# A change to a kernel

A Trainium2 kernel in raw Bass. Each change is traced through the code before it is run; then its result is given, and at the end why.

## The inputs

From the reference program:

~~~python
D_MODEL = 1024
BATCH = 1
SEQ = 512
DEPTH = 2
MEM_LEN = 256
D_FF = ((8 * D_MODEL // 3 + 255) // 256) * 256
D_MIX = D_MODEL
W_A = 3 * D_MIX // 8
W_B = 3 * D_MIX // 8
W_C = D_MIX - W_A - W_B
RG_BLOCK = 64
RG_HEADS = W_A // RG_BLOCK
RG_CONV_K = 4
RG_C = 8.0
GLA_HEADS = 4
GLA_DV = W_B // GLA_HEADS
GLA_DK = GLA_DV // 2
GLA_RANK = 16
GLA_TAU = 16.0
GLA_CHUNK = 64
CONV_K = 31
CONV_GROUPS = 4
XA_HEADS = 4
XA_HEAD_DIM = D_MODEL // XA_HEADS
ALPHA = (2.0 * DEPTH) ** 0.25
BETA = (8.0 * DEPTH) ** -0.25
EPS = 1e-5
SPLIT_SIZES = (W_A, W_A, GLA_HEADS * GLA_DK, GLA_HEADS * GLA_DK, W_B, W_B, GLA_RANK, 2 * W_C)
N_IN_COLS = 2 * W_A + 2 * GLA_HEADS * GLA_DK + 2 * W_B + GLA_RANK + 2 * W_C
kernel_name = "hybrid_rglru_gla_conformer_deepnorm"
~~~

The reference program's inputs, by name, type and shape:

~~~text
x: float32 [1, 512, 1024]
mem: float32 [1, 256, 1024]
ffn1_w_in: float32 [2, 1024, 5632]
ffn1_w_out: float32 [2, 2816, 1024]
ln1_g: float32 [2, 1024]
ln1_b: float32 [2, 1024]
mix_w_in: float32 [2, 1024, 2448]
rg_conv_w: float32 [2, 4, 384]
rg_conv_b: float32 [2, 384]
rg_w_r: float32 [2, 6, 64, 64]
rg_b_r: float32 [2, 384]
rg_w_i: float32 [2, 6, 64, 64]
rg_b_i: float32 [2, 384]
rg_lambda: float32 [2, 384]
gla_w_gate: float32 [2, 16, 192]
gla_b_gate: float32 [2, 192]
gla_norm_g: float32 [2, 96]
cv_dw_w: float32 [2, 31, 256]
cv_dw_b: float32 [2, 256]
cv_gn_g: float32 [2, 256]
cv_gn_b: float32 [2, 256]
mix_w_out: float32 [2, 1024, 1024]
ln2_g: float32 [2, 1024]
ln2_b: float32 [2, 1024]
xa_w_q: float32 [2, 1024, 1024]
xa_w_kv: float32 [2, 1024, 2048]
xa_w_o: float32 [2, 1024, 1024]
ln3_g: float32 [2, 1024]
ln3_b: float32 [2, 1024]
ffn2_w_in: float32 [2, 1024, 5632]
ffn2_w_out: float32 [2, 2816, 1024]
ln4_g: float32 [2, 1024]
ln4_b: float32 [2, 1024]
~~~

## The kernel

This version passes the check below. Parts that the changes do not touch are left out, as marked.

~~~python
import concourse.bass as bass
from concourse import mybir
from contextlib import ExitStack
F32 = mybir.dt.float32
F32R = mybir.dt.float32r
U32 = mybir.dt.uint32
ALU = mybir.AluOpType
ACT = mybir.ActivationFunctionType
AX = mybir.AxisListType
LAYERS = 2
SEQ = 512
D = 1024
MEM = 256
D_FF = 2816
P = 128
KT = D // P
FT = D_FF // P
TT = SEQ // P
ALPHA = (2.0 * LAYERS) ** 0.25
EPS = 1e-5
W_A, W_B, W_C = 384, 384, 256
AT, CT = W_A // P, W_C // P
RG_K, CONV_K = 4, 31
HEADS, DK, DV, RANK, CHUNK = 4, 48, 96, 16, 64
NCHUNK = SEQ // CHUNK
LR_ROW = DV
DVT = 3
MIXK = AT + HEADS + CT
# ... lines 29 to 47 stand in the diff
    return (layer * SLOTS + s) % SPLIT
HALF = SEQ // 2
HALVES = (slice(0, HALF), slice(HALF, SEQ))
BY_HALVES = (True, False, True, True)
# ... lines 52 to 63 left out
def x_count(layer, n, k, h=0):
# ... lines 65 to 81 left out
NC_ = 897
MIX_STEPS = [("xa", 0, 0, None), ("xa", 1, 1, None), ("xa", 2, 0, ("xa", 0)),
             ("cg", 0, 1, ("xa", 1)), ("ca", 0, 2, None), ("k", 0, 0, ("xa", 2)),
             ("k", 1, 1, ("cg", 0)), ("q", 0, 0, ("k", 0)), ("q", 1, 1, ("k", 1)),
# ... lines 86 to 98 stand in the diff
        return 3
    return HEADS if s - S_MIX in [MIX_SLOT["g", j] for j in range(DVT)] else 1
def raw_count(n):
    return 16 * sum(pieces(i % SLOTS) for i in range(n % RAW, n + 1, RAW))
# ... lines 103 to 106 left out
EV = {e: n + 1 for n, e in enumerate(EVAC)}
MIX_ORDER = [("r", 0), ("r", 1), ("r", 2), ("h", 0), ("h", 1), ("h", 2), ("h", 3),
             ("c", 0), ("c", 1)]
MIXED = [("r", 0), ("r", 1), ("r", 2), ("h", 0), ("h", 1), ("h", 2), ("c", 0), ("c", 1)]
# ... lines 111 to 113 left out
U_SPACE = 1088
SHIFT = U_SPACE + KT * MEM - 6 * SEQ
U_BANK = (6, 7, 4, 5)
def hybrid_decoder(nc, x_in, mem_in, consts_in, vecs_in, mats_in, w_in1, w_out1, w_in2, w_out2,
                   w_mix, w_v, w_mixout, w_kv, w_q, w_o, out):
    ctx = ExitStack()
    with ctx:
        def sb(name, shape, dt=F32):
            return ctx.enter_context(nc.sbuf_tensor(name, shape, dt))
        def sem(name):
            return ctx.enter_context(nc.semaphore(name))
        x = sb("x", [P, KT, SEQ])
        act_hi = sb("act_hi", [P, KT, SEQ], F32R)
        act_lo = sb("act_lo", [P, KT, SEQ], F32R)
        raw = sb("raw", [P, RAW, UNITS * P])
        w_hi = sb("w_hi", [P, SPLIT, UNITS * P], F32R)
        w_lo = sb("w_lo", [P, SPLIT, UNITS * P], F32R)
# ... lines 131 to 140 left out
        with ExitStack() as part:
            h_hi = part.enter_context(nc.sbuf_tensor("h_hi", [P, FT, SEQ], F32R))
            h_lo = part.enter_context(nc.sbuf_tensor("h_lo", [P, FT, SEQ], F32R))
        with ExitStack() as part:
            tmp = part.enter_context(nc.sbuf_tensor("tmp", [P, 2 * FT * SEQ], F32))
        def overlay(name, at, shape):
            with ExitStack() as part:
                part.enter_context(nc.sbuf_tensor("before_" + name, [P, at], F32))
                return part.enter_context(nc.sbuf_tensor(name, shape, F32R))
# ... lines 150 to 159 left out
        region_end = ctx.enter_context(nc.sbuf_tensor("region", [P, 2 * FT * SEQ], F32))
        psum = ctx.enter_context(nc.psum_tensor("psum", [P, 8, SEQ], F32))
# ... lines 162 to 166 left out
        def bank(b, rows=P, cols=SEQ):
            return psum[0:rows, b, 0:cols]
# ... lines 169 to 188 left out
        mem_raw = tmp[:, U_SPACE:U_SPACE + KT * MEM].rearrange("p (k m) -> p k m", k=KT)
# ... lines 190 to 217 left out
        def mixed_tile(k):
            kind, i = MIXED[k]
            return {"r": XC, "c": CC, "h": OO}[kind][i]
        consts_loaded = sem("consts_loaded")
        x_loaded = [sem(f"x_loaded{part}") for part in range(4)]
        vectors_loaded, mem_loaded = sem("vectors_loaded"), sem("mem_loaded")
        raw_loaded = [sem(f"raw_loaded{j}") for j in range(RAW)]
        w_hi_made = sem("w_hi_made")
        slot_split = sem("slot_split")
        slot_multiplied = sem("slot_multiplied")
# ... lines 228 to 230 left out
        gate_silu = sem("gate_silu")
        h_made = sem("h_made")
        h_split = sem("h_split")
# ... lines 234 to 239 left out
        half_done = sem("half_done")
# ... lines 241 to 249 left out
        rg_scanned = sem("rg_scanned")
# ... lines 251 to 282 left out
        def _(sp):
            def begin(layer, s):
                n = layer * SLOTS + s
                if n >= RAW:
                    sp.wait_ge(slot_split, n - RAW + 1)
                return raw[:, n % RAW, 0:slot_width(s)], raw_loaded[n % RAW]
            def rows(dram, n):
                return dram[bass.ds(n, 1)].rearrange("a p n -> (a p) n")
            def by_tile(t):
                return t.rearrange("p (k c) -> p k c", c=P)
            def load(dram, layer, s, i, per_layer):
                to, loaded = begin(layer, s)
                sp.dma_start(to, rows(dram, layer * per_layer + i)).then_inc(loaded, 16)
# ... lines 296 to 301 stand in the diff
                to, loaded = begin(layer, s)
                to, key, low = by_tile(to), by_tile(mix_tile(layer, "k", 0)), by_tile(
                    mix_tile(layer, "g", 0))
                sp.dma_start(to[:, :, 0:DK], key[:, :, 0:DK]).then_inc(loaded, 16)
                sp.dma_start(to[:, :, CHUNK:P], key[:, :, CHUNK:P]).then_inc(loaded, 16)
                sp.dma_start(to[:, :, DK:CHUNK],
                             low[:, :, LR_ROW:LR_ROW + RANK]).then_inc(loaded, 16)
            def head_gates(layer, s, j):
                to, loaded = begin(layer, s)
                for h in range(HEADS):
                    sp.dma_start(by_tile(to)[:, :, h * 32:(h + 1) * 32],
                                 by_tile(mix_tile(layer, "g", h))[:, :, j * 32:(j + 1) * 32]
                                 ).then_inc(loaded, 16)
            def mixed_weights(layer, s, m):
                to, loaded = begin(layer, s)
                src = rows(w_mixout, layer * KT + m)
                sp.dma_start(to[:, 0:AT * P], src[:, 0:AT * P]).then_inc(loaded, 16)
                for h in range(HEADS):
                    sp.dma_start(by_tile(to[h * 32:(h + 1) * 32, AT * P:(AT + DVT) * P]),
                                 src[0:DV, (AT + h) * P:(AT + h + 1) * P].rearrange(
                                     "(j i) c -> i j c", j=DVT)).then_inc(loaded, 16)
                sp.dma_start(to[:, (AT + DVT) * P:MIXT * P],
# ... lines 324 to 338 stand in the diff
                        head_gates(layer, S_MIX + s, i)
                    else:
                        load(w_mix, layer, S_MIX + s, MIX_AT[kind, i], len(MIX_TILES))
                stage(w_kv, layer, S_K, 8, 16)
                for m in range(KT):
                    mixed_weights(layer, S_MIXOUT + m, m)
                stage(w_kv, layer, S_V, 8, 16, 8)
# ... lines 346 to 352 stand in the diff
                    sp.dma_start(out[:, k:k + 2, HALVES[h]],
                                 x[:, k:k + 2, HALVES[h]]).then_inc(out_stored, 16)
            sp.wait_ge(out_stored, 128)
        @block.gpsimd
        def _(pool):
            def split(layer, s):
                n = layer * SLOTS + s
                pool.wait_ge(w_hi_made, n + 1)
                width = slot_width(s)
                nc.gpsimd.tensor_tensor(w_lo[:, n % SPLIT, 0:width], raw[:, n % RAW, 0:width],
                                        w_hi[:, n % SPLIT, 0:width].bitcast(F32),
                                        ALU.subtract).then_inc(slot_split, 1)
            def split_first_x():
                for k in range(KT):
                    pool.wait_ge(x_hi_made, k + 1)
                    nc.gpsimd.tensor_tensor(act_lo[:, k, :], x[:, k, :],
                                            act_hi[:, k, :].bitcast(F32),
                                            ALU.subtract).then_inc(x_split, 1)
            def split_x(layer, n, h, k):
                cols = HALVES[h]
                pool.wait_ge(x_hi_made, x_count(layer, n, k + 1, h))
                nc.gpsimd.tensor_tensor(act_lo[:, k:k + 2, cols], x[:, k:k + 2, cols],
                                        act_hi[:, k:k + 2, cols].bitcast(F32),
# ... lines 376 to 386 stand in the diff
            for layer in range(0, LAYERS):
                if layer == 0:
                    slots(layer, 0, 2)
# ... lines 390 to 398 stand in the diff
                    nc.gpsimd.tensor_tensor(act_lo[:, k, :], mixed_tile(k),
                                            act_hi[:, k, :].bitcast(F32),
# ... lines 401 to 407 stand in the diff
                nc.tensor.matmul(o, a_hi, b_hi, start=start, stop=False)
                nc.tensor.matmul(o, a_hi, b_lo, start=False, stop=False)
                return nc.tensor.matmul(o, a_lo, b_hi, start=False, stop=stop)
            def weight(r, u):
                return w_hi[:, r, u * P:(u + 1) * P], w_lo[:, r, u * P:(u + 1) * P]
            def act(k):
                return act_hi[:, k, :], act_lo[:, k, :]
            def hi_ready(layer, s):
                pe.wait_ge(w_hi_made, layer * SLOTS + s + 1)
            def slot_ready(layer, s):
                pe.wait_ge(slot_split, layer * SLOTS + s + 1)
            def tile_of(layer, s, o, operand, n, start=True, stop=True, hi_arrived=None,
                        lo_arrived=None):
                r = ring(layer, s)
                hi_ready(layer, s)
                for k in range(n):
                    hi = weight(r, k)[0]
                    b_hi, b_lo = operand(k)
                    if hi_arrived:
                        hi_arrived(k)
                    nc.tensor.matmul(o, hi, b_hi, start=start and k == 0, stop=False)
                    if lo_arrived:
                        lo_arrived(k)
                    nc.tensor.matmul(o, hi, b_lo, start=False, stop=False)
                slot_ready(layer, s)
                for k in range(n):
                    last = nc.tensor.matmul(o, weight(r, k)[1], operand(k)[0],
                                            start=False, stop=stop and k == n - 1)
                last.then_inc(slot_multiplied, 1)
            def tokens_of(layer, s, n, outs, a_hi, a_lo, width, k0, summed=None):
                r = ring(layer, s)
                hi_ready(layer, s)
                for u in range(n):
                    for t, o in enumerate(outs):
                        for a in (a_hi, a_lo):
                            nc.tensor.matmul(o, a[:, k0 + u, t * P:(t + 1) * P],
                                             w_hi[:, r, u * width:(u + 1) * width],
                                             start=k0 + u == 0 and a is a_hi, stop=False)
                slot_ready(layer, s)
                for t, o in enumerate(outs):
                    for u in range(n):
                        last = nc.tensor.matmul(o, a_hi[:, k0 + u, t * P:(t + 1) * P],
                                                w_lo[:, r, u * width:(u + 1) * width],
                                                start=False, stop=k0 + u == KT - 1)
                    if summed and t < len(outs) - 1:
                        last.then_inc(summed, 1)
                last.then_inc(slot_multiplied, 1)
            def first_pair(layer, s, n, hi_arrived, lo_arrived, act=act):
                slot_ready(layer, s)
                slot_ready(layer, s + 1)
                for k in range(n):
                    hi_arrived(k)
                    b_hi, b_lo = act(k)
                    for j in range(2):
                        for part in range(2):
                            nc.tensor.matmul(bank(j), weight(ring(layer, s + j), k)[part], b_hi,
                                             start=k == 0 and part == 0, stop=False)
                    lo_arrived(k)
                    for j in range(2):
                        last = nc.tensor.matmul(bank(j), weight(ring(layer, s + j), k)[0], b_lo,
                                                start=False, stop=k == n - 1)
                        if k == n - 1:
                            last.then_inc(slot_multiplied, 1)
# ... lines 471 to 476 left out
            def first_pair_by_halves(layer, s, x_layer, n):
                def hi_by_hi(g, k, cols, start=False):
                    nc.tensor.matmul(psum[:, g, cols], weight(ring(layer, s + g), k)[0],
                                     act_hi[:, k, cols],
                                     start=start, stop=False)
                def lo_by_hi(g, k, cols):
                    nc.tensor.matmul(psum[:, g, cols], weight(ring(layer, s + g), k)[1],
                                     act_hi[:, k, cols],
                                     start=False, stop=False)
                def hi_by_lo(g, k, cols, stop=False):
                    return nc.tensor.matmul(psum[:, g, cols], weight(ring(layer, s + g), k)[0],
                                            act_lo[:, k, cols],
                                            start=False, stop=stop)
                def x_hi(h, k):
                    pe.wait_ge(x_hi_made, x_count(x_layer, n, k + 1, h))
                def x_lo(h, k):
                    pe.wait_ge(x_split, x_count(x_layer, n, k + 1, h))
                a, b = HALVES
                hi_ready(layer, s)
                for k in range(0, 4, 2):
# ... lines 497 to 499 left out
                    slot_ready(layer, s)
                    for u in range(k, k + 2):
                        lo_by_hi(0, u, a)
                stats_rest(x_layer, n, 1)
                hi_ready(layer, s + 1)
# ... lines 505 to 517 left out
                slot_ready(layer, s + 1)
# ... lines 519 to 541 left out
                hi_by_lo(0, KT - 1, b, stop=True).then_inc(slot_multiplied, 1)
# ... lines 543 to 546 left out
                last.then_inc(slot_multiplied, 1)
            def column_means(o, sources, cols, start, stop):
                for source in sources:
                    last = nc.tensor.matmul(o, average, source[:, cols],
                                            start=start and source is sources[0],
                                            stop=stop and source is sources[-1])
# ... lines 553 to 569 left out
            def ffn(layer, f, n):
                base = layer * (2 * FT) + f * FT
                def pair(i):
                    s = S_IN[f] + 2 * i
                    if i >= 2:
                        pe.wait_ge(gate_silu, base + i - 1)
                        pe.wait_ge(h_made, base + i - 1)
                    for g in range(2):
                        tile_of(layer, s + g, bank(2 * (i % 2) + g), act, KT)
                if f == 0 and layer == 0:
                    first_pair(layer, S_IN[f], KT, *first_x())
                elif f == 0:
                    first_pair_by_halves(layer, S_IN[f], layer - 1, 3)
                else:
                    first_pair_by_halves(layer, S_IN[f], layer, 2)
# ... lines 585 to 631 stand in the diff
                for m in range(m0, m1):
                    if m >= 2:
                        pe.wait_ge(z_added, z_count(layer, n, m - 2))
                    tile_of(layer, s0 + m, bank(m % 2), act, units)
            def mixer(layer):
                E = layer * EVACS
                def project(kind, i):
                    free = BANK_FREE[kind, i]
                    if free:
                        pe.wait_ge(evac, E + EV[free])
                    if kind == "ca":
                        pe.wait_ge(xc_ready, layer * AT + AT)
                    tile_of(layer, S_MIX + MIX_SLOT[kind, i], bank(MIX_BANK[kind, i]), act, KT)
# ... lines 645 to 656 left out
                        last = nc.tensor.matmul(
                            bank(6 + g), mats[0:CHUNK, (2 * AT + g) * P:][:, 0:P],
                            KK[0][0:CHUNK, :], start=True, stop=True)
                    last.then_inc(gla_gate_ready, 1)
# ... lines 661 to 670 stand in the diff
                    for t in range(TT):
                        for g in range(2):
                            last = nc.tensor.transpose(
                                psum[:, 6 + t // 2,
# ... lines 675 to 738 left out
                def memory_key(m):
# ... lines 740 to 745 left out
                    tile_of(layer, S_K + m, bank((m + 1) % 2, P, MEM),
                            lambda k: (mem_hi[:, k, :], mem_lo[:, k, :]), KT)
                first_pair_by_halves(layer, S_MIX, layer, 0)
# ... lines 749 to 793 left out
                tile_of(layer, S_MIXOUT, bank(0), act, MIXT,
                        hi_arrived=lambda k: pe.wait_ge(mixed_hi, layer * MIXT + k + 1),
                        lo_arrived=mixed_lo)
                out_rest(layer, S_MIXOUT, 1, MIXT, act, 1, KT)
            def attention(layer):
                def memory_values(half, s):
                    tokens_of(layer, S_V + 4 * half + s, 2,
                              [bank(V_BANK[half] + m) for m in range(2)],
# ... lines 802 to 811 left out
                def q_tile(m):
                    if m >= 2:
                        pe.wait_ge(q_split, layer * KT + m - 1)
                    if m == 0:
                        pe.wait_ge(kv_read, layer * 12 + 11)
                        tile_of(layer, S_Q, bank(0), act, KT, True, True, *x_arrived(layer, 1))
# ... lines 818 to 820 left out
                    tile_of(layer, S_Q + m, bank(m % 2), act, KT)
# ... lines 822 to 873 left out
                first_pair(layer, S_AO, KT, context_arrived,
                           lambda k: pe.wait_ge(ctx_split, layer * KT + k + 1), ctx_operand)
                out_rest(layer, S_AO, 2, KT, ctx_operand, 2, KT - 2)
                def half_hi(m, o, cols):
                    for k in range(KT):
                        w = weight(ring(layer, S_AO + m), k)[0]
                        nc.tensor.matmul(o, w, q_hi[:, k, cols], start=k == 0, stop=False)
                        nc.tensor.matmul(o, w, q_lo[:, k, cols], start=False, stop=False)
                def half_lo(m, o, cols):
                    for k in range(KT):
                        last = nc.tensor.matmul(o, weight(ring(layer, S_AO + m), k)[1],
# ... lines 885 to 888 left out
                for m in range(KT - 2, KT):
                    pe.wait_ge(z_added, z_count(layer, 2, m - 2))
                    hi_ready(layer, S_AO + m)
                    half_hi(m, psum[:, m % 2, a], a)
                    slot_ready(layer, S_AO + m)
                    half_lo(m, psum[:, m % 2, a], a).then_inc(half_done, 1)
# ... lines 895 to 897 left out
                half_lo(KT - 2, psum[:, 2, b], b).then_inc(slot_multiplied, 1)
                stats_first(layer, 2, 1)
                half_hi(KT - 1, psum[:, 3, b], b)
                half_lo(KT - 1, psum[:, 3, b], b).then_inc(slot_multiplied, 1)
# ... lines 902 to 907 left out
        def _(act):
            A = nc.scalar.activation
            def vec(c, rows=P):
                return vecs[0:rows, c:c + 1]
            for part in range(4):
                act.dma_start(x[:, 2 * part:2 * part + 2, :],
                              x_in[:, 2 * part:2 * part + 2, :]).then_inc(x_loaded[part], 16)
            act.dma_start(consts[:, :], consts_in).then_inc(consts_loaded, 16)
# ... lines 916 to 928 stand in the diff
            w_hi_of(1)
# ... lines 930 to 935 stand in the diff
                    act.wait_ge(z_summed, sum_count(layer, n, m - 2))
                A(zsq(m)[:, cols], x[:, m, cols], ACT.Square).then_inc(z_squared, 1)
            def root_table():
                A(small[:, 46:47], small[:, 47:48], ACT.Abs_reciprocal_sqrt)
# ... lines 940 to 952 left out
            def scaled(layer, n, k):
                affine(layer, n, k, slice(0, SEQ))
                act.drain()
                A(act_hi[:, k, :], x[:, k, :], ACT.Copy).then_inc(x_hi_made, 1)
            def scaled_pair(layer, n, h, k):
# ... lines 958 to 961 left out
                    last.then_inc(x_finished, 2)
                    return
                act.drain()
                A(act_hi[:, k:k + 2, cols], x[:, k:k + 2, cols], ACT.Copy).then_inc(x_hi_made, 2)
# ... lines 966 to 982 stand in the diff
                s0 = layer * SLOTS + S_IN[f]
                for i in range(FT):
                    w_hi_of(s0 + 2 * i + SPLIT)
                    if i >= 2:
                        act.wait_ge(h_made, base + i - 1)
                    A(work[:, i % 2, :], bank(2 * (i % 2)), ACT.Silu).then_inc(gate_silu, 1)
                    w_hi_of(s0 + 2 * i + 1 + SPLIT)
                    if f == 0 and i in (4, 5):
                        decay_rates(layer, i - 4)
# ... lines 992 to 1002 stand in the diff
                def l(n):
                    return lam[:, n * AT:(n + 1) * AT]
                if part == 0:
                    act.wait_ge(vectors_loaded, (layer + 1) * VECTOR_LOADS * 16)
# ... lines 1007 to 1015 left out
            def mixer(layer):
                def read(kind, i):
                    step(layer, S_MIX + MIX_SLOT[kind, i])
                    return bank(MIX_BANK[kind, i])
                def l(n):
                    return lam[:, n * AT:(n + 1) * AT]
                def rg_sigmoids(t):
                    for g, (dst, c) in enumerate(((RR, V_BR), (II, V_BI))):
# ... lines 1024 to 1048 left out
                def memory_key(m):
                    step(layer, S_K + m)
                    A(k_st[:, m, :], bank((m + 1) % 2, P, MEM), ACT.Copy).then_inc(kv_read, 1)
                def hi(k):
                    kind, i = MIXED[k]
                    if kind == "r":
                        act.wait_ge(rg_mixed, layer * AT + i + 1)
                    if kind == "h":
                        act.wait_ge(head_mixed, layer * DVT + i + 1)
                    A(act_hi[:, k, :], mixed_tile(k), ACT.Copy).then_inc(mixed_hi, 1)
                for t in range(AT):
                    A(xa_pad[:, t, RG_K - 1:], read("xa", t), ACT.Copy).then_inc(evac, 1)
                A(CC[0], read("cg", 0), ACT.Sigmoid).then_inc(evac, 1)
                step(layer, S_MIX + MIX_SLOT["ca", 0])
                rg_sigmoids(0)
                rg_sigmoids(1)
                A(KK[0], read("k", 0), ACT.Copy).then_inc(evac, 1)
# ... lines 1066 to 1072 left out
                A(KK[1], read("k", 1), ACT.Copy).then_inc(evac, 1)
# ... lines 1074 to 1083 left out
                A(QQ[0], read("q", 0), ACT.Copy).then_inc(evac, 1)
                for t in range(AT):
                    A(RR[t], TH[t], ACT.Sqrt).then_inc(rg_factors, 1)
                for g in range(2):
                    act.wait_ge(gla_cum, layer * 2 + g + 1)
                    A(EB[g], bank(6 + g), ACT.Exp, scale=1 / 16)
                    A(KI[g], bank(6 + g), ACT.Exp, scale=-1 / 16)
                    if g:
                        A(QQ[1], read("q", 1), ACT.Copy).then_inc(evac, 1)
# ... lines 1093 to 1099 stand in the diff
                A(GG[0], read("g", 0), ACT.Silu).then_inc(evac, 1)
                act.wait_ge(ktok_ready, layer + 1)
                A(k_tok[:, :, :].rearrange("p t e -> p (t e)"),
                  psum[:, 6:8, :].rearrange("p b s -> p (b s)"), ACT.Copy).then_inc(ktok_read, 1)
                A(GG[1], read("g", 1), ACT.Silu).then_inc(evac, 1)
                act.wait_ge(gla_qk, layer * 2 + 2)
                A(GG[2], read("g", 2), ACT.Silu).then_inc(evac, 1)
                act.wait_ge(score_ready, layer * 2 + 2)
                act.wait_ge(mem_loaded, layer * 16 + 16)
                A(mem_hi, mem_raw, ACT.Copy).then_inc(mem_hi_made, 1)
                act.wait_ge(rg_scanned, layer * AT + AT)
# ... lines 1111 to 1140 left out
                for m in range(KT):
                    step(layer, S_MIXOUT + m)
                    square(layer, 1, m, m, slice(0, SEQ))
            def attention(layer):
                step(layer, S_V)
                step(layer, S_V + 1)
                square_of_mean(layer, 1, 0)
                root(layer, 1, 0)
                for k in range(KT):
                    if k in (0, 1, 3, 5):
                        step(layer, S_V + 2 + (k + 1) // 2)
                    scaled(layer, 1, k)
                    if k == 4:
                        for m in range(2):
                            A(v_st[:, m, 0:SEQ], bank(V_BANK[0] + m), ACT.Copy).then_inc(kv_read, 1)
                step(layer, S_V + 6)
                act.wait_ge(v_summed, layer * 2 + 2)
                A(v_st[:, 0, SEQ:], bank(V_BANK[1]), ACT.Copy).then_inc(kv_read, 1)
                step(layer, S_V + 7)
                A(v_st[:, 1, SEQ:], bank(V_BANK[1] + 1), ACT.Copy).then_inc(kv_read, 1)
                act.wait_ge(kv_split, layer * 2 + 2)
                def q_tile(m):
                    step(layer, S_Q + m)
                    A(q_hi[:, m, :], bank(m % 2), ACT.Copy).then_inc(q_hi_made, 1)
# ... lines 1165 to 1175 left out
                def turned(h):
# ... lines 1177 to 1179 left out
                    A(pT_hi[:, :, :], psum[:, 4:6, :], ACT.Copy).then_inc(pT_hi_made, 1)
                def context(h):
                    for e in range(2):
                        act.wait_ge(ctx_ready, layer * KT + 2 * h + e + 1)
                        A(q_hi[:, 2 * h + e, :], bank(6 + e), ACT.Copy).then_inc(ctx_hi_made, 1)
# ... lines 1185 to 1199 left out
                for m in range(KT - 2):
                    step(layer, S_AO + m)
# ... lines 1202 to 1207 left out
                scaled_by_halves(layer, 2, layer * SLOTS + S_IN[1], square_b)
# ... lines 1209 to 1229 left out
        def _(dve):
# ... lines 1231 to 1240 left out
            def vec(c, rows=P):
                return vecs[0:rows, c:c + 1]
            def done(layer, s):
                dve.wait_ge(slot_multiplied, layer * SLOTS + s + 1)
            def residual(layer, n, s0, per_tile, alpha, between=None):
                dve.drain()
                V.memset(work[:, 0:2, :], 0.0)
                for m in range(WHOLE[n]):
                    if between and m in between:
                        between[m]()
                    done(layer, s0 + (m + 1) * per_tile - 1)
                    V.scalar_tensor_tensor(x[:, m, :], x[:, m, :], alpha, bank(m % 2), ALU.mult,
                                           ALU.add).then_inc(z_added, 1)
                    if m == KT - 1:
                        return
                    dve.drain()
                    V.tensor_tensor(zsum, zsum, x[:, m, :], ALU.add)
                    dve.wait_ge(z_squared, z_count(layer, n, m))
                    V.tensor_tensor(zsqsum, zsqsum, zsq(m), ALU.add).then_inc(z_summed, 1)
# ... lines 1260 to 1315 left out
            def ffn(layer, f, n):
                base = layer * (2 * FT) + f * FT
                for i in range(FT):
                    h, hi, lo = work[:, 2 + i % 2, :], h_hi[:, i, :], h_lo[:, i, :]
                    done(layer, S_IN[f] + 2 * i + 1)
                    dve.wait_ge(gate_silu, base + i + 1)
                    V.tensor_tensor(h, work[:, i % 2, :], bank(2 * (i % 2) + 1),
                                    ALU.mult).then_inc(h_made, 1)
                    dve.drain()
                    V.tensor_copy(hi, h)
                    dve.drain()
# ... lines 1327 to 1338 stand in the diff
                def l(n):
                    return lam[:, n * AT:(n + 1) * AT]
                dve.wait_ge(lam_log, layer + 1)
                V.tensor_scalar(l(4), l(1), 2.0, None, ALU.add)
# ... lines 1343 to 1363 left out
            def mixer(layer):
# ... lines 1365 to 1379 left out
                def gated_input(t):
                    done(layer, S_MIX + MIX_SLOT["ca", t])
# ... lines 1382 to 1397 left out
                def scanned(t):
# ... lines 1399 to 1406 left out
                    V.tensor_tensor_scan(XC[t], TH[t], RR[t], 0.0, ALU.mult,
                                         ALU.add).then_inc(rg_scanned, 1)
# ... lines 1409 to 1460 left out
                def split_memory():
                    dve.wait_ge(mem_hi_made, layer + 1)
                    V.tensor_tensor(mem_lo, mem_raw, mem_hi.bitcast(F32),
# ... lines 1464 to 1516 left out
                for k in range(AT, MIXT):
                    dve.wait_ge(mixed_hi, layer * MIXT + k + 1)
                    V.tensor_tensor(act_lo[:, k, :], mixed_tile(k), act_hi[:, k, :].bitcast(F32),
# ... lines 1520 to 1527 left out
                residual(layer, 1, S_MIXOUT, 1, ALPHA, {3: keys_hi, 5: keys_lo})
            def attention(layer):
                norm(layer, 1, EPS)
                for k in range(KT):
                    dve.wait_ge(x_hi_made, x_count(layer, 1, k))
                    V.tensor_tensor(act_lo[:, k, :], x[:, k, :], act_hi[:, k, :].bitcast(F32),
# ... lines 1534 to 1582 left out
                residual(layer, 2, S_AO, 1, ALPHA)
                for m in range(KT - 2, KT):
                    dve.wait_ge(half_done, layer * HALF_TILES + HALF_BASE[2] + m - KT + 3)
                    half_added(m, m % 2, HALVES[0], ALPHA)
                def added_b():
                    for m in range(KT - 2, KT):
                        done(layer, S_AO + m)
                        half_added(m, m - KT + 4, HALVES[1], ALPHA)
# ... lines 1591 to 1596 left out
def kernel(**inputs):
# ... lines 1598 to 1601 left out
    L = LAYERS
# ... lines 1603 to 1607 left out
    def ffn_in(w):
        w = w.reshape(L, KT, P, 2, FT, P).transpose(0, 4, 3, 2, 1, 5)
        return np.ascontiguousarray(w).reshape(L * 2 * FT, P, KT * P)
    def ffn_out(w):
        w = w.reshape(L, 2, FT // 2, P, KT, P).transpose(0, 4, 1, 3, 2, 5)
        return np.ascontiguousarray(w).reshape(L * 2 * KT, P, FT // 2 * P)
# ... lines 1614 to 1628 left out
    w_mix = tiles(np.concatenate([parts[n][:, :, i * P:(i + 1) * P] for n, i, _, _ in MIX_TILES], 2))
    w_v = np.ascontiguousarray(v.reshape(L, 2, 4, P, W_B).transpose(0, 1, 3, 2, 4)).reshape(
        L * 2, P, 4 * W_B)
    mo = np.zeros((L, MIXK * P, D), f32)
    src = a["mix_w_out"]
    for n, (kind, i) in enumerate(MIX_ORDER):
        rows, at = {"r": (P, i * P), "h": (DV, W_A + i * DV), "c": (P, W_A + W_B + i * P)}[kind]
        mo[:, n * P:n * P + rows] = src[:, at:at + rows]
# ... lines 1637 to 1658 left out
    for g_, n in enumerate(("rg_w_r", "rg_w_i")):
# ... lines 1660 to 1676 left out
    arrays = {
        "x_in": features(a["x"][0]), "mem_in": features(a["mem"][0]), "consts_in": consts,
        "vecs_in": vecs, "mats_in": mats,
        "w_in1": ffn_in(a["ffn1_w_in"]), "w_out1": ffn_out(a["ffn1_w_out"]),
        "w_in2": ffn_in(a["ffn2_w_in"]), "w_out2": ffn_out(a["ffn2_w_out"]),
        "w_mix": w_mix, "w_v": w_v, "w_mixout": tiles(mo, MIXK), "w_kv": w_kv,
# ... lines 1683 to 1685 left out
    args = [nc.dram_tensor(n, t.shape, mybir.dt.from_np(t.dtype), kind="ExternalInput").ap()
            for n, t in arrays.items()]
    out = nc.dram_tensor("out", (P, KT, SEQ), F32, kind="ExternalOutput").ap()
# ... lines 1689 to 1692 left out
~~~

## The check

Each version is built for the chip and then run in the instruction-level simulator with its race detector on. The run must end, and the outputs must be finite and agree with the reference within bounds. A version can fail by a data race, a semaphore race, a deadlock, NaN or inf, wrong values, a read of memory that it has not written, or a refusal by the build. The simulator fills memory that was never written with NaN and refuses most reads of bytes that still belong to an earlier tile.

## Change 1, to the kernel above

~~~diff
--- before.py
+++ after.py
@@ -29,19 +29,28 @@
 MIXT = AT + DVT + CT
 XH, XD = 4, 256
 XSCALE = XD ** -0.5
-UNITS = 12
-RAW, SPLIT = 4, 2
-S_IN = (0, 119)
-S_OUT = (44, 163)
-S_MIX, S_K, S_MIXOUT, S_V, S_Q, S_AO = 60, 79, 87, 95, 103, 111
-SLOTS = 179
-V_SLOT = 11
-MIX_SLOTS, MEM_SLOT = 19, 16
+UNITS = 8
+RAW, SPLIT = 4, 4
+OUT_UNITS = (0, 8, 15, 22)
+OUT_SLOTS = len(OUT_UNITS) - 1
+V_SLOT, V_SLOTS = 11, 4
+MIX_SLOTS, MEM_SLOT = 16 + V_SLOTS + 1, 14 + V_SLOTS
+S_IN = (0, 44 + KT * OUT_SLOTS + MIX_SLOTS + 40)
+S_OUT = (S_IN[0] + 44, S_IN[1] + 44)
+S_MIX = S_OUT[0] + KT * OUT_SLOTS
+S_K = S_MIX + MIX_SLOTS
+S_MIXOUT, S_V, S_Q, S_AO = S_K + 8, S_K + 16, S_K + 24, S_K + 32
+SLOTS = S_OUT[1] + KT * OUT_SLOTS
+def out_part(s):
+    if S_OUT[0] <= s < S_MIX:
+        return (s - S_OUT[0]) % OUT_SLOTS
+    return (s - S_OUT[1]) % OUT_SLOTS if s >= S_OUT[1] else None
 def slot_width(s):
-    if S_OUT[0] <= s < S_MIX or s >= S_OUT[1]:
-        return FT // 2 * P
-    if S_MIX + V_SLOT <= s < S_MIX + V_SLOT + 2:
-        return 4 * W_B
+    r = out_part(s)
+    if r is not None:
+        return (OUT_UNITS[r + 1] - OUT_UNITS[r]) * P
+    if S_MIX + V_SLOT <= s < S_MIX + V_SLOT + V_SLOTS:
+        return KT // V_SLOTS * W_B
     return KT * P
 TOTAL = LAYERS * SLOTS
 def ring(layer, s):
@@ -86,13 +95,15 @@
              ("cg", 1, 0, ("q", 0)), ("ca", 1, 3, None), ("g", 0, 1, ("q", 1)),
              ("g", 1, 0, ("cg", 1)), ("g", 2, 1, ("g", 0)), ("ya", 0, 0, ("g", 1)),
              ("ya", 1, 1, ("g", 2)), ("ya", 2, 0, ("ya", 0))]
-MIX_SLOT = {(k, i): n if n < V_SLOT else n + 2 for n, (k, i, _, _) in enumerate(MIX_STEPS)}
+MIX_SLOT = {(k, i): n if n < V_SLOT else n + V_SLOTS for n, (k, i, _, _) in enumerate(MIX_STEPS)}
 MIX_BANK = {(k, i): b for k, i, b, _ in MIX_STEPS}
 BANK_FREE = {(k, i): w for k, i, _, w in MIX_STEPS}
 MIX_TILES = [(k, i, None, None) for k, n in (("xa", 3), ("ya", 3), ("k", 2), ("q", 2), ("g", 4),
                                              ("ca", 2), ("cg", 2)) for i in range(n)]
 MIX_AT = {(k, i): n for n, (k, i, _, _) in enumerate(MIX_TILES)}
 def pieces(s):
+    if out_part(s) == 1:
+        return 2
     if S_MIXOUT <= s < S_V:
         return 2 + HEADS
     if s - S_MIX == MIX_SLOT["k", 0]:
@@ -296,6 +307,19 @@
             def stage(dram, layer, s0, n, per_layer=None, first=0):
                 for i in range(n):
                     load(dram, layer, s0 + i, first + i, per_layer or n)
+            def hidden_weights(dram, layer, s0):
+                half = FT // 2
+                for m in range(KT):
+                    for r in range(OUT_SLOTS):
+                        to, loaded = begin(layer, s0 + OUT_SLOTS * m + r)
+                        u0, u1 = OUT_UNITS[r:r + 2]
+                        for p in range(2):
+                            a, b = max(u0, p * half), min(u1, (p + 1) * half)
+                            if a < b:
+                                sp.dma_start(to[:, (a - u0) * P:(b - u0) * P],
+                                             rows(dram, (layer * KT + m) * 2 + p)[
+                                                 :, (a - p * half) * P:(b - p * half) * P]
+                                             ).then_inc(loaded, 16)
             def mix_tile(layer, kind, i):
                 return rows(w_mix, layer * len(MIX_TILES) + MIX_AT[kind, i])
             def first_keys(layer, s):
@@ -324,15 +348,18 @@
                              src[:, (AT + HEADS) * P:MIXK * P]).then_inc(loaded, 16)
             for layer in range(0, LAYERS):
                 stage(w_in1, layer, S_IN[0], 44)
-                stage(w_out1, layer, S_OUT[0], 16)
+                hidden_weights(w_out1, layer, S_OUT[0])
                 for s in range(MIX_SLOTS):
-                    if V_SLOT <= s < V_SLOT + 2:
-                        load(w_v, layer, S_MIX + s, s - V_SLOT, 2)
+                    if V_SLOT <= s < V_SLOT + V_SLOTS:
+                        to, loaded = begin(layer, S_MIX + s)
+                        v, width = s - V_SLOT, slot_width(S_MIX + s)
+                        sp.dma_start(to, rows(w_v, layer * 2 + v // 2)[
+                            :, v % 2 * width:(v % 2 + 1) * width]).then_inc(loaded, 16)
                         continue
                     if s == MEM_SLOT:
                         sp.wait_ge(rg_scanned, layer * AT + AT)
                         sp.dma_start(mem_raw, mem_in).then_inc(mem_loaded, 16)
-                    kind, i = MIX_STEPS[s if s < V_SLOT else s - 2][0:2]
+                    kind, i = MIX_STEPS[s if s < V_SLOT else s - V_SLOTS][0:2]
                     if (kind, i) == ("k", 0):
                         first_keys(layer, S_MIX + s)
                     elif kind == "g":
@@ -346,7 +373,7 @@
                 stage(w_q, layer, S_Q, 8)
                 stage(w_o, layer, S_AO, 8)
                 stage(w_in2, layer, S_IN[1], 44)
-                stage(w_out2, layer, S_OUT[1], 16)
+                hidden_weights(w_out2, layer, S_OUT[1])
             for h in range(2):
                 for k in range(0, KT, 2):
                     sp.wait_ge(x_finished, h * KT + k + 2)
@@ -376,11 +403,11 @@
                                         ALU.subtract).then_inc(x_split, 2)
             def after_norm(layer, s, x_layer, n):
                 split(layer, s)
-                split_x(x_layer, n, 0, 0)
                 split(layer, s + 1)
                 for h in range(2):
-                    for k in range(0 if h else 2, KT, 2):
+                    for k in range(0, KT, 2):
                         split_x(x_layer, n, h, k)
+                    split(layer, s + 2 + h)
             def slots(layer, s0, s1):
                 for s in range(s0, s1):
                     split(layer, s)
@@ -390,9 +417,9 @@
                     split_first_x()
                 else:
                     after_norm(layer, 0, layer - 1, 3)
-                slots(layer, 2, S_MIX)
+                slots(layer, 4 if layer else 2, S_MIX)
                 after_norm(layer, S_MIX, layer, 0)
-                slots(layer, S_MIX + 2, S_K + 2)
+                slots(layer, S_MIX + 4, S_K + 2)
                 for k in range(AT):
                     split(layer, S_K + 2 + k)
                     pool.wait_ge(mixed_hi, layer * MIXT + k + 1)
@@ -401,7 +428,7 @@
                                             ALU.subtract).then_inc(mixed_split, 1)
                 slots(layer, S_K + 2 + AT, S_IN[1])
                 after_norm(layer, S_IN[1], layer, 2)
-                slots(layer, S_IN[1] + 2, SLOTS)
+                slots(layer, S_IN[1] + 4, SLOTS)
         @block.tensor
         def _(pe):
             def passes(o, a_hi, a_lo, b_hi, b_lo, start, stop):
@@ -585,47 +612,49 @@
                 for i in range(1, FT):
                     pair(i)
                 def hidden(r):
-                    return lambda u: (h_hi[:, FT // 2 * r + u, :], h_lo[:, FT // 2 * r + u, :])
+                    return lambda u: (h_hi[:, OUT_UNITS[r] + u, :], h_lo[:, OUT_UNITS[r] + u, :])
                 for m in range(KT - 1):
                     if m >= 2:
                         pe.wait_ge(z_added, z_count(layer, n, m - 2))
-                    for r in range(2):
-                        pe.wait_ge(h_split, base + (r + 1) * FT // 2)
-                        tile_of(layer, S_OUT[f] + 2 * m + r, bank(m % 2), hidden(r), FT // 2,
-                                r == 0, r == 1)
-                def hi_passes(r, u0, u1, o, cols):
-                    for u in range(u0, u1):
-                        w, v = weight(ring(layer, s + r), u)[0], FT // 2 * r + u
+                    for r in range(OUT_SLOTS):
+                        pe.wait_ge(h_split, base + OUT_UNITS[r + 1])
+                        tile_of(layer, S_OUT[f] + OUT_SLOTS * m + r, bank(m % 2), hidden(r),
+                                OUT_UNITS[r + 1] - OUT_UNITS[r],
+                                r == 0, r == OUT_SLOTS - 1)
+                def units(r):
+                    return OUT_UNITS[r + 1] - OUT_UNITS[r]
+                def hi_passes(r, o, cols):
+                    for u in range(units(r)):
+                        w, v = weight(ring(layer, s + r), u)[0], OUT_UNITS[r] + u
                         nc.tensor.matmul(o, w, h_hi[:, v, cols], start=v == 0, stop=False)
                         nc.tensor.matmul(o, w, h_lo[:, v, cols], start=False, stop=False)
                 def lo_passes(r, o, cols):
-                    for u in range(FT // 2):
-                        v = FT // 2 * r + u
+                    for u in range(units(r)):
+                        v = OUT_UNITS[r] + u
                         last = nc.tensor.matmul(o, weight(ring(layer, s + r), u)[1], h_hi[:, v, cols],
                                                 start=False, stop=v == FT - 1)
                     return last
                 m = KT - 1
-                s = S_OUT[f] + 2 * m
+                s = S_OUT[f] + OUT_SLOTS * m
                 a, b = HALVES
                 pe.wait_ge(z_added, z_count(layer, n, m - 2))
                 o = psum[:, m % 2, a]
-                hi_ready(layer, s)
-                hi_passes(0, 0, FT // 2, o, a)
-                slot_ready(layer, s)
-                lo_passes(0, o, a)
-                hi_ready(layer, s + 1)
-                hi_passes(1, 0, FT // 2, o, a)
-                slot_ready(layer, s + 1)
-                lo_passes(1, o, a).then_inc(half_done, 1)
+                for r in range(OUT_SLOTS):
+                    hi_ready(layer, s + r)
+                    hi_passes(r, o, a)
+                    slot_ready(layer, s + r)
+                    last = lo_passes(r, o, a)
+                last.then_inc(half_done, 1)
                 o = psum[:, 3, b]
-                hi_passes(0, 0, 4, o, b)
+                hi_passes(0, o, b)
+                lo_passes(0, o, b).then_inc(slot_multiplied, 1)
                 stats_first(layer, n, 0)
                 stats_rest(layer, n, 0)
-                hi_passes(0, 4, FT // 2, o, b)
-                lo_passes(0, o, b).then_inc(slot_multiplied, 1)
-                hi_passes(1, 0, FT // 2, o, b)
+                hi_passes(1, o, b)
+                lo_passes(1, o, b).then_inc(slot_multiplied, 1)
+                hi_passes(2, o, b)
                 stats_first(layer, n, 1)
-                lo_passes(1, o, b).then_inc(slot_multiplied, 1)
+                lo_passes(2, o, b).then_inc(slot_multiplied, 1)
                 if layer == LAYERS - 1 and f == 1:
                     stats_rest(layer, n, 1)
             def out_rest(layer, s0, n, units, act, m0, m1):
@@ -661,10 +690,10 @@
                 def values():
                     pe.wait_ge(rg_gate_read, layer * 6 + 6)
                     pe.wait_ge(gla_exp, layer * 2 + 2)
-                    for s in range(2):
-                        tokens_of(layer, S_MIX + V_SLOT + s, 4,
+                    for s in range(V_SLOTS):
+                        tokens_of(layer, S_MIX + V_SLOT + s, KT // V_SLOTS,
                                   [bank(4 + t, P, W_B) for t in range(TT)],
-                                  act_hi, act_lo, W_B, s * 4)
+                                  act_hi, act_lo, W_B, s * (KT // V_SLOTS))
                 def turned_keys():
                     pe.wait_ge(evac, E + EV["v", 3])
                     pe.wait_ge(gla_qk, layer * 2 + 2)
@@ -916,13 +945,14 @@
             act.wait_ge(eps_set, 1)
             A(small[:, 46:47], small[:, 47:48], ACT.Silu)
             def w_hi_of(n):
+                if n >= TOTAL:
+                    return
                 if n >= SPLIT:
                     act.wait_ge(slot_multiplied, n - SPLIT + 1)
-                if n < TOTAL:
-                    act.wait_ge(raw_loaded[n % RAW], raw_count(n))
-                    width = slot_width(n % SLOTS)
-                    A(w_hi[:, n % SPLIT, 0:width], raw[:, n % RAW, 0:width],
-                      ACT.Copy).then_inc(w_hi_made, 1)
+                act.wait_ge(raw_loaded[n % RAW], raw_count(n))
+                width = slot_width(n % SLOTS)
+                A(w_hi[:, n % SPLIT, 0:width], raw[:, n % RAW, 0:width],
+                  ACT.Copy).then_inc(w_hi_made, 1)
             def step(layer, s):
                 w_hi_of(layer * SLOTS + s + SPLIT)
             w_hi_of(0)
@@ -930,6 +960,8 @@
             for k in range(KT):
                 act.wait_ge(x_loaded[k // 2], 16)
                 A(act_hi[:, k, :], x[:, k, :], ACT.Copy).then_inc(x_hi_made, 1)
+            w_hi_of(2)
+            w_hi_of(3)
             def square(layer, n, m, part, cols):
                 act.wait_ge(z_added, z_count(layer, n, part))
                 if m >= 2:
@@ -966,17 +998,19 @@
             def scaled_by_halves(layer, n, next_s, square_b):
                 square_of_mean(layer, n, 0)
                 root(layer, n, 0)
-                w_hi_of(next_s)
+                if n != 2:
+                    w_hi_of(next_s + 1)
                 scaled_pair(layer, n, 0, 0)
                 scaled_pair(layer, n, 0, 2)
                 square_b()
-                w_hi_of(next_s + 1)
+                w_hi_of(next_s + 2)
                 square_of_mean(layer, n, 1)
                 scaled_pair(layer, n, 0, 4)
                 root(layer, n, 1)
                 scaled_pair(layer, n, 0, 6)
                 for k in range(0, KT, 2):
                     scaled_pair(layer, n, 1, k)
+                w_hi_of(next_s + 3)
                 silu_table()
             def ffn(layer, f, n):
                 base = layer * (2 * FT) + f * FT
@@ -992,11 +1026,11 @@
                 root_table()
                 s0 = layer * SLOTS + S_OUT[f]
                 for m in range(KT - 1):
-                    for r in range(2):
-                        w_hi_of(s0 + 2 * m + r + SPLIT)
+                    for r in range(OUT_SLOTS):
+                        w_hi_of(s0 + OUT_SLOTS * m + r + SPLIT)
                     square(layer, n, m, m, slice(0, SEQ))
                 square(layer, n, KT - 1, KT - 1, HALVES[0])
-                scaled_by_halves(layer, n, s0 + 16,
+                scaled_by_halves(layer, n, s0 + KT * OUT_SLOTS,
                                  lambda: square(layer, n, KT - 1, KT, HALVES[1]))
             def decay_rates(layer, part):
                 lm = vecs[:, V_LAM:V_LAM + AT]
@@ -1093,7 +1127,7 @@
                     A(GP[g], GP[g], ACT.Exp, scale=1 / 16).then_inc(gla_exp, 1)
                 A(CC[1], read("cg", 1), ACT.Sigmoid).then_inc(evac, 1)
                 step(layer, S_MIX + MIX_SLOT["ca", 1])
-                for s in range(2):
+                for s in range(V_SLOTS):
                     step(layer, S_MIX + V_SLOT + s)
                 for t in range(TT):
                     A(v_tok[:, t, :], bank(4 + t, P, W_B), ACT.Copy).then_inc(evac, 1)
@@ -1327,12 +1361,12 @@
                     V.tensor_tensor(lo, h, hi.bitcast(F32), ALU.subtract).then_inc(h_split, 1)
                     if f == 0 and i == 5:
                         decay_rates(layer)
-                residual(layer, n, S_OUT[f], 2, 2 * ALPHA)
+                residual(layer, n, S_OUT[f], OUT_SLOTS, 2 * ALPHA)
                 m = KT - 1
                 dve.wait_ge(half_done, layer * HALF_TILES + HALF_BASE[n] + 1)
                 half_added(m, m % 2, HALVES[0], 2 * ALPHA)
                 def added_b():
-                    done(layer, S_OUT[f] + 2 * KT - 1)
+                    done(layer, S_OUT[f] + OUT_SLOTS * KT - 1)
                     half_added(m, 3, HALVES[1], 2 * ALPHA)
                 norm_by_halves(layer, n, 4 * EPS, added_b)
             def decay_rates(layer):
~~~

### Trace

1. The hunks in order.
- Constants: UNITS 12→8, SPLIT 2→4, RAW stays 4. FFN-out weights use three slots per tile (8, 7, 7 units), and V uses four slots. Slot bases, `slot_width` and `MIX_SLOT` change.
- `pieces`: a middle out-slot takes 2 DMAs.
- SP: `hidden_weights` is new, V loads become half-rows, and tile indices shift.
- Pool: `after_norm` splits slots s..s+3, and later `slots` ranges start at +4.
- PE: `ffn` runs three parts per tile with a reordered half-b tail. `values` runs four slots.
- ACT: `w_hi_of` returns early for n >= TOTAL, slots 2 and 3 are made at the start, and `scaled_by_halves` and the step loops change.
- DVE: `per_tile` and the last slot use OUT_SLOTS.

2. Slot numbers. S_OUT[0]=44 and S_MIX=44+24=68. MIX_SLOTS=16+4+1=21, so S_K=89, S_MIXOUT=97, S_V=105, S_Q=113, S_AO=121. S_IN[1]=44+24+21+40=129, which is S_AO+8. S_OUT[1]=173 and SLOTS=197. MIX_STEPS holds 17 entries, and 17+4=21 agrees. MEM_SLOT=18 is entry 14 (`ya` 0), as 16 was with two V slots. The ranges have no gap.

3. Space and widths. Bytes per partition: `raw` goes 24576→16384, and `w_hi` and `w_lo` each go 12288→16384. The sum stays 49152. The widest slots are 8·128=1024 columns (KT tiles, MIXT tiles, part 0); V needs 2·384=768. All fit UNITS*P=1024.

4. Does `hidden_weights` deliver the right bytes and counts? half=11. r=0 covers units 0..8, one DMA from p=0. r=1 covers 8..15: p=0 gives 8..11 (columns 0..384 of the slot) and p=1 gives 11..15 (columns 384..896, source columns 0..512). r=2 covers 15..22, one DMA with source columns 512..1408. The row index `(layer * KT + m) * 2 + p` matches `ffn_out`, transposed to (L, KT, 2, P, FT/2, P). `pieces` returns 2 exactly for `out_part(s) == 1`, and `raw_count` sums pieces over the same ring index. Each wait therefore asks for the full total. The next load into that buffer is held by `slot_split`, so no two slots' loads share a semaphore in flight.

5. V loads. v=0..3 reads row `layer * 2 + v // 2`, columns 0..768 or 768..1536, which is k pair 2v, 2v+1 of `w_v`. `tokens_of` gets n=2 and k0=0,2,4,6. Start is only at k0+u==0, stop only at 7. Correct.

6. ACT order of slots; is every n made once, ascending? Start: 0, 1, 2, 3. `ffn` i=0..21 gives 4..47. The out loop gives 48..68 (m=6, r=2: 44+20+4). `scaled_by_halves` with next_s=68 and n=0 gives 69, 70, 71. The mixer's first `step` gives 72. For n=2, `step(S_AO+5)` has already made S_AO+9=130, so skipping next_s+1 is right; 131 and 132 follow. The next `ffn` starts at 129+4=133. For n=3 in layer 0, next_s=197; the out loop makes 197, then 198..200, and layer 1 begins at 197+4=201. No hole.

7. Reuse of ring slots. `w_hi` n waits slot_multiplied >= n-3, so slot n-4 is multiplied. PE waited `slot_ready` before that slot's lo passes, so Pool had finished with it too. Raw n waits slot_split >= n-3. Because RAW equals SPLIT, the raw load behind `w_hi` n needs split n-4, already implied by the multiply. The longer lookahead creates no new Pool cycle.

8. `step` is also the data wait before ACT reads a bank: with n=s+SPLIT it still waits s+1. The early return drops that wait only when n >= TOTAL=394. Affected calls are the last out call (n=394) and the final `scaled_by_halves`. There `square` has its own `z_added` wait, and no bank read in the printed lines relies on the lost wait.

9. Half-b tail of the last out tile, layer 0: slots 65, 66, 67. All are resident with ring 4: `w_hi` 67 waits slot 63 and 68 waits slot 64. Half a runs r=0..2; `last.then_inc(half_done, 1)` follows the stop at v=21. Half b starts at v=0 in bank 3 and increments slot_multiplied once each for 65, 66, 67, in order. The lo passes of part 0 move before the statistics; PE executes in order and they need nothing further from ACT.

10. Can ACT and PE lock here? `w_hi_of(69)` waits 66, met after `lo_passes(0, o, b)`, which precedes the statistics. `square_b` needs DVE's `done(layer, S_OUT[f] + OUT_SLOTS * KT - 1)`, slot 67, reached after `stats_first(layer, n, 1)`, as before. `w_hi_of(70)` needs 67 and `w_hi_of(71)` needs 68, both already met by then. For n=2, 131 waits slot 127 (S_AO+6), which PE finishes before half b of its last tile. No cycle.

11. Pool in `after_norm`: split 68, split 69, half-a x, split 70, half-b x, split 71. ACT makes 69 before `scaled_pair(…0, 0)` when n is 0 or 3, and it already exists when n=2. It makes 70 after `square_b` and before pair (0,4), whose x split Pool does before asking for 70. 71 follows all pairs. PE's first pair needs only 68 and 69. Consistent.

12. Layer-0 start: Pool runs `slots(0, 0, 2)`, the x splits, then from 2. ACT makes 0, 1, the x copies, 2, 3. `first_pair` waits for slots 0 and 1 only. Closed. h_split waits become base+8, +15, +22, matching the units read.

13. The memory gate: SP stops at mixer slot 18 for `rg_scanned`. ACT's `step` on the fourth V slot (14) now makes slot 18 and so waits for the scan before the `v_tok` copies. Formerly the stop came at `g` 1 (slot 14+2=16), after the `k_tok` copy. Does the scan need `v_tok`, `GG[0]` or `k_tok`? The scan is `XC[t], TH[t], RR[t]`, and ACT's `Sqrt` into RR with rg_factors comes before the V steps, as do gla_exp, `cg` 1 and `ca` 1. A cycle needs DVE to put a wait on later ACT work ahead of `scanned`; that calling order is left out. The printed operands show no such dependency.

14. Weighing: indices, counts, ring reuse and PSUM flags all close. The riskiest new access is `w_hi` n over a four-deep ring, closed by `act.wait_ge(slot_multiplied, n - SPLIT + 1)`. The remaining doubt is the earlier scan wait in step 13, a possible deadlock resting on unprinted DVE order. The forecast is that this version will pass.

Verdict before the run: it passes the check (chance of passing: 80 in 100).

### Result

The version failed with a data race.

~~~text
PsumBankConflict: PSUM bank conflict (core 0): PE WRITE(psum) and the earlier Activation READ(psum) both use PSUM bank 0, partitions 0-31, and nothing orders them: the earlier instruction is Activation instruction #94 and engine PE is only synchronized with Activation instructions through #93.
Prior Instruction I-14108 : ACT Activation wait:S[h_made]>=19 out=[dt.float32@work_set:[[2048, 128], [1, 512]]] in=[dt.float32@psum_set:[[4096, 128], [1, 512]], 0, 1, 0] func=ActivationFunctionType.Silu  update:S[gate_silu]++1
Current Instruction I-3091 :  PE Matmult wait:S[w_hi_made]>=45 out=[dt.float32@psum_set:[[4096, 128], [1, 512]]] in=[dt.float32r@h_hi_set:[[11264, 128], [1, 512]], dt.float32r@w_hi_set:[[4096, 128], [1, 128]]] start_tensor_calc=True stop_tensor_calc=False tile_size=(128, 128) tile_position=(0, 0) 
~~~

## Trying a fix

The PE matmul waits for `w_hi_made` >= 45, so it opens the first FFN-out tile (slot 44, bank 0). The prior Activation Silu waits for `h_made` >= 19, so it is `i` = 20 and reads bank 0. With `SPLIT` = 2, ACT made slot 44 by `w_hi_of(s0 + 2 * i + SPLIT)` at `i` = 21, after that Silu; the weight wait thereby freed the bank. `SPLIT` = 4 moves it to `i` = 20, just before the Silu. `h_split` >= 8 covers only early tiles. PE needs 21 `gate_silu` increments before bank 0; waiting there keeps the longer lookahead. Bank 1 needs nothing: part 2 of tile 0 already waits for all 22 `h_split`. Other printed bank reuse has explicit waits or later normalization dependencies.

~~~diff
--- before.py
+++ after.py
@@ -614,4 +614,5 @@
                 def hidden(r):
                     return lambda u: (h_hi[:, OUT_UNITS[r] + u, :], h_lo[:, OUT_UNITS[r] + u, :])
+                pe.wait_ge(gate_silu, base + FT - 1)
                 for m in range(KT - 1):
                     if m >= 2:
~~~

The count `base + FT - 1` is reached by Silu 20, the last reader of bank 0, in both layers and both FFNs. That Silu needs slot 40 multiplied and `h_made` 19, both supplied before the new wait, so PE and ACT cannot lock. Remaining risks are left-out bank waits that leaned on the shorter lookahead, and the earlier scan gate of step 13. These keep the chance below certainty. Chance of passing: 77 in 100.

The patched version passed the check.

The run confirms that the added wait clears the race and that no other fault shows in the check; the patched version was not run on a chip. It cures the fault and gives up no legal overlap, since the next PE write goes to bank 0. "Other printed bank reuse has explicit waits" goes too far: for some reuses, such as `memory_key`, the waits would stand in left-out lines, so that was a guess.

## Why change 1 failed

The rule comes from the message and the Trainium skill's PSUM page: a TensorE write and a ScalarE read in one bank and quadrant must be ordered. Before the change, only the place of weight copies in ACT's program order supplied that. On a chip an overlap raises `PSUM_COLLISION`, and an early write destroys the gate. Harm is possible: `pair(21)` runs in between, but where slot 44 arrives late, its copy holds back both the matmul and the Silu behind it, and the two may then overlap (not run).

The trace in hindsight. Step 6 is where the evidence was lost. It recorded "`ffn` i=0..21 gives 4..47" and checked only for holes, not where each copy falls relative to the Silu beside it. Step 8 treated `step` as a data wait for ACT, but did not see `w_hi_made` as PE's evidence that a bank had been read. Step 12 closed the `h_split` waits as "matching the units read", although base+8 says nothing about the last gate's read. No step asked who last read bank 0 before the m=0 tile.

The printed `pair` waits, `bank(2 * (i % 2))` and `bank(m % 2)` showed the gap. Step 14's "PSUM flags all close" covered accumulation, not bank reuse, so its claim that the scan wait was the remaining doubt was false, as was its forecast.

The slot numbers of step 2 and the piece counts of step 4 hold. The doubt in step 13 is not what failed: the patched version keeps that earlier scan wait and its run ended, so the wait is no deadlock in the check.

To carry over. When a change moves a semaphore's increment in an engine's program order, as a deeper prefetch ring does, recompute where each increment falls, and check every reuse of a PSUM bank or a buffer whose only ordering was that semaphore.
